# A change to a kernel

A Trainium2 kernel in raw Bass for eight cores. Each change is traced through the code before it is run; then its result is given, and at the end why.

## The inputs

From the reference program:

~~~python
D_MODEL = 2048
BATCH = 1
SEQ = 512
DEPTH = 1
CHUNK = 64
Q_BLOCK = 128
HEAD_DIM = 128
N_HEADS = D_MODEL // HEAD_DIM
A_HEADS = N_HEADS // 4
A_SUB = HEAD_DIM // 2
B_HEADS = N_HEADS // 2
B_KV_HEADS = B_HEADS // 4
WINDOW = 128
W_CHUNKS = WINDOW // CHUNK
C_HEADS = N_HEADS - A_HEADS - B_HEADS
IDX_HEADS = 8
IDX_DIM = 64
TOPK_MAX = 256
NUM_BUCKETS = 32
MAX_DISTANCE = 128
D_FF = 5632
CONV_W = 3
EPS = 1e-6
A_Q = A_HEADS * 2 * A_SUB
A_V = A_HEADS * HEAD_DIM
B_Q = B_HEADS * HEAD_DIM
B_KV = B_KV_HEADS * HEAD_DIM
C_Q = C_HEADS * HEAD_DIM
C_KV = HEAD_DIM
C_IQ = IDX_HEADS * IDX_DIM
IN_SIZES = (A_Q, A_Q, A_V, B_Q, B_KV, B_KV, C_Q, C_KV, C_KV, C_IQ, IDX_DIM, IDX_HEADS)
SPLIT_POINTS = tuple(int(s) for s in np.cumsum(IN_SIZES)[:-1])
D_IN = int(sum(IN_SIZES))
kernel_name = 'hybrid_parallel_heads_chunk_causal_encoder'
_drawn_inputs = setup_inputs
def setup_inputs(seed: int = 0) -> dict:
    key = jax.random.key(seed)
    ks = jax.random.split(key, 24)
    def nrm(k, shape, s):
        return jax.random.normal(k, shape, jnp.float32) * s
    def gain(k, shape):
        return 1.0 + 0.05 * jax.random.normal(k, shape, jnp.float32)
    return {
        'x': nrm(ks[0], (BATCH, SEQ, D_MODEL), 1.0),
        'rel_bias': nrm(ks[1], (NUM_BUCKETS, N_HEADS), 0.3),
        'norm1_g': gain(ks[2], (DEPTH, D_MODEL)),
        'w_in': nrm(ks[3], (DEPTH, D_MODEL, D_IN), D_MODEL ** -0.5),
        'a_q_norm': gain(ks[4], (DEPTH, A_SUB)),
        'a_k_norm': gain(ks[5], (DEPTH, A_SUB)),
        'a_lambda_q1': nrm(ks[6], (DEPTH, A_SUB), 0.1),
        'a_lambda_k1': nrm(ks[7], (DEPTH, A_SUB), 0.1),
        'a_lambda_q2': nrm(ks[8], (DEPTH, A_SUB), 0.1),
        'a_lambda_k2': nrm(ks[9], (DEPTH, A_SUB), 0.1),
        'a_subln': gain(ks[10], (DEPTH, HEAD_DIM)),
        'b_q_norm': gain(ks[11], (DEPTH, HEAD_DIM)),
        'b_k_norm': gain(ks[12], (DEPTH, HEAD_DIM)),
        'b_sinks': nrm(ks[13], (DEPTH, B_HEADS), 0.5),
        'c_q_norm': gain(ks[14], (DEPTH, HEAD_DIM)),
        'c_k_norm': gain(ks[15], (DEPTH, HEAD_DIM)),
        'w_out': nrm(ks[16], (DEPTH, D_MODEL, D_MODEL), D_MODEL ** -0.5),
        'norm2_g': gain(ks[17], (DEPTH, D_MODEL)),
        'w_up': nrm(ks[18], (DEPTH, D_MODEL, 2 * D_FF), D_MODEL ** -0.5),
        'conv_w': nrm(ks[19], (DEPTH, CONV_W, D_FF), CONV_W ** -0.5),
        'conv_b': nrm(ks[20], (DEPTH, D_FF), 0.02),
        'w_down': nrm(ks[21], (DEPTH, D_FF, D_MODEL), D_FF ** -0.5),
    }
def setup_inputs(seed=0):
    import zlib
    import numpy as np
    out = dict(_drawn_inputs(seed))
    spreads = {}
    factors = {'a_q_norm': 2.92,
     'a_lambda_q1': 157.688,
     'a_lambda_k2': 135.146,
     'b_q_norm': 8.0,
     'b_k_norm': 8.0,
     'b_sinks': 8.0,
     'c_q_norm': 8.0,
     'c_k_norm': 8.0,
     'conv_b': 5.46,
     'a_subln': 3.111,
     'a_lambda_k1': 5.055}
    for name, (base, spread) in spreads.items():
        noise = np.random.default_rng([zlib.crc32(name.encode()), seed]).standard_normal(out[name].shape)
        drawn = base * np.exp(spread * noise) if base else spread * noise
        out[name] = __import__('jax').numpy.asarray(drawn.astype(out[name].dtype))
    for name, factor in factors.items():
        out[name] = (out[name] * factor).astype(out[name].dtype)
    return out
~~~

## The kernel

This version passes the check below. Parts that the changes do not touch are left out, as marked.

~~~python
import math
import numpy as np
import concourse.bass as bass
from concourse import mybir
F32 = mybir.dt.float32
F32R = mybir.dt.float32r
ALU = mybir.AluOpType
ACT = mybir.ActivationFunctionType
AX = mybir.AxisListType
CORES = 8
P = 128
SEQ, D = 512, 2048
CHUNK = 64
HD = 128
A_SUB = HD // 2
IDX_HEADS, IDX_DIM = 8, 64
TOPK = 128
BUCKETS = 32
D_FF = 5632
EPS = 1e-6
LAM_INIT = 0.8 - 0.6 * math.exp(0.0)
HIDDEN = -1e30
TAKEN = -(2.0 ** 127)
CONV_W = 3
OWN = SEQ // CORES
ROWS = OWN + CONV_W - 1
TT = SEQ // P
KT = D // P
BLK = 512
COLS = D // BLK
HEADS = D // HD
SUPER = D_FF // BLK
FT = D_FF // P
BIAS_SPAN = 640
B_KEYS = 256
B_SLOT = SEQ - B_KEYS
MAX_DISTANCE = 128
FAR = (SEQ - ROWS + 1 - MAX_DISTANCE) // 4 * 4
B_NEAR = SEQ - 3 * CHUNK
W_IN_BLOCKS = [
    ("ckv", [(3584, 128), (4352, 72), (3712, 128)], (0, 1, 2, 3)),
    ("iq", [(3840, 512)], None),
    ("ak", [(512, 512)], (0, 1, 2, 3)),
    ("aq", [(0, 512)], None),
    ("cq", [(3072, 512)], None),
    ("bkv", [(2560, 512)], (2, 3)),
    ("bq0", [(1536, 512)], None),
    ("bq1", [(2048, 512)], None),
    ("xv", [], None),
    ("av", [(1024, 512)], None),
]
BLOCK = {name: b for b, (name, _, _) in enumerate(W_IN_BLOCKS)}
NORMS = {"ckv": (1, 128), "ak": (8, 64), "bkv": (2, 128), "aq": (8, 64), "cq": (4, 128), "bq0": (4, 128), "bq1": (4, 128)}
G1, G2, PA_Q, PA_K, PB_Q, PB_K, PC_Q, PC_K, PA_SUB, N_PARAMS = 0, 16, 32, 33, 34, 35, 36, 37, 38, 39
GAIN = {"ckv": PC_K, "ak": PA_K, "bkv": PB_K, "aq": PA_Q, "cq": PC_Q, "bq0": PB_Q, "bq1": PB_Q}
Q_HEADS = {"aq": 0, "cq": 12, "bq0": 4, "bq1": 8}
K_PIECES = {"ckv": 1, "ak": 4, "bkv": 2}
HEAD_ORDER = [0, 1, 2, 3, 12, 13, 14, 15, 4, 5, 6, 7, 8, 9, 10, 11]
GROUPS = [HEAD_ORDER[4 * g:4 * g + 4] for g in range(4)]
OUT_GROUPS = [1, 0, 2, 3]
OUT_TILES = [(GROUPS[g][0] + 2 * j, c) for g in OUT_GROUPS[:2] for c in range(COLS) for j in range(2)]
OUT_COLS_AT = len(OUT_TILES)
OUT_TILES += [(GROUPS[g][0] + 2 * j, c) for c in range(COLS) for g in OUT_GROUPS[2:] for j in range(2)]
OUT_COL_TILES = (len(OUT_TILES) - OUT_COLS_AT) // COLS
PAIRS = KT // 2
IN_TILES = PAIRS * len(W_IN_BLOCKS)
CKV_FIRST = 2
IN_ORDER = [(BLOCK["ckv"], j) for j in range(CKV_FIRST)]
for j in range(PAIRS):
    IN_ORDER += [(BLOCK["iq"], j)] + [(BLOCK["ckv"], j + CKV_FIRST)] * (j + CKV_FIRST < PAIRS)
for name in ("aq", "ak", "bkv", "cq", "bq0", "bq1"):
    IN_ORDER += [(BLOCK[name], j) for j in range(PAIRS)]
for j in range(PAIRS):
    IN_ORDER += [(BLOCK["xv"], j), (BLOCK["av"], j)]
TILE_NO = {(W_IN_BLOCKS[b][0], j): i for i, (b, j) in enumerate(IN_ORDER)}
LAST_OF = {b: TILE_NO[name, PAIRS - 1] for name, b in BLOCK.items()}
EVAC_ORDER = sorted(LAST_OF, key=LAST_OF.get)
Q_BANK = {"iq": 7, "aq": 0}
ROW_BLOCKS = {"cq": (0, 7), "bq0": (1, 2), "bq1": (7, 3)}
WIDE_BLOCKS = [BLOCK[name] for name in ROW_BLOCKS]
NARROW = [BLOCK[name] for name in ("iq", "ak", "aq", "bkv")]
XV_BANKS, MIXED_X_RING, AV_BANK = (0, 1), 3, 3
OUT_BANKS, OUT_HALO = (0, 1, 7, 3), 2
UP_BANKS, GATE_BANKS = (7, 2), (0, 1)
XV_AT = TILE_NO["xv", 0]
OUT_AT = IN_TILES
UP_AT = OUT_AT + len(OUT_TILES)
DOWN_AT = UP_AT + 2 * PAIRS * SUPER
DOWN_PAIRS = FT // 2
TILES = DOWN_AT + COLS * DOWN_PAIRS
OUT_PARTS = [(c, slice(c * BLK, (c + 1) * BLK)) for c in range(COLS - 1)]
OUT_PARTS += [(COLS - 1, slice(n, n + BLK // 2)) for n in (D - BLK, D - BLK // 2)]
HI_RING = 5
AHEAD = HI_RING - 1
SOFT_RING, PT_RING, OT_RING = 4, 2, 3
SQ_RING = 8
COL_GROUPS = 4
B_HALF_END = TILE_NO["bkv", PAIRS // 2 - 1] + 1
KEYS_END = LAST_OF[BLOCK["bkv"]] + 1
WIDE_FROM = KEYS_END
HALO = ROWS - OWN
INDEX_END, XQ_BEGIN, A_KEYS_END, C_END, C_SOFT_END, NAT_END, SOFT_END = 32, 37, 50, 62, 65, 54, 73
SPARE_END, MIX_END, A_END = 62, 90, 90
def group_of(f):
    return "a" if f < 4 else "b" if f < 12 else "c"
def width(i):
    return sum(n for _, n in W_IN_BLOCKS[IN_ORDER[i][0]][1]) if i < IN_TILES else BLK
def parts_of(i):
    return 4 if i < IN_TILES and W_IN_BLOCKS[IN_ORDER[i][0]][2] else 2
def program_steps():
    beside = [[] for _ in range(4 * (TILES + 8))]
    def put(at, *new):
        beside[int(4 * at + 1e-6)] += new
    put(4.25, ("bias_copy",))
    for part, at in enumerate((1.25, 3, 6.75, 10)):
        put(at, ("sumsq", part))
    put(11, ("ss",))
    put(12.75, ("rstd1q",))
    put(15.75, ("lam",))
    for name, norm, root, scale, turn, apart in (("ckv", 17, 18.5, 20, 23.5, 0.25), ("ak", 32, 33.75, 36, 38.25, 0.5), ("bkv", 40, 41.5, 44.5, 51.5, 1)):
        b = BLOCK[name]
        for n, t in enumerate(W_IN_BLOCKS[b][2]):
            put(norm + apart * n, ("knorm", b, t))
            put(scale + apart * n, ("kscale", b, t))
        put(root, ("kroot", b))
        for j in range(K_PIECES[name]):
            put(turn + apart * j, ("kturn", b, j))
    put(18, ("iw",))
    for name, norm, scale, turn in (("aq", 27.25, 28.25, 29.25), ("cq", 51.25, 53.25, 55), ("bq0", 58.5, 61, 63), ("bq1", 65.5, 66.75, 67.5)):
        b = BLOCK[name]
        if name in ROW_BLOCKS:
            put(LAST_OF[b] + (1 if name == "bq1" else 1.75), ("evac", b))
        put(norm, ("qnorm", b))
        put(scale, ("qscale", b))
        put(turn, ("qturn", b))
    put(20, ("iqturn",))
    put(22.25, ("ikturn",))
    for h in range(IDX_HEADS):
        put(24.25 + 0.25 * h, ("index", h))
    for r in range(TOPK // 8):
        put(26.5 + 0.3 * r, ("topk", r))
    put(33, ("hide",))
    for n, load, parts in ((0, B_HALF_END, (38, 39)), (1, B_HALF_END, (40, 41)), (2, 44.5, (49, 50)), (3, 48.75, (54, 55)),
                           (4, 58, (63,)), (5, SPARE_END + 0.25, (65.5,))):
        put(load, ("bias_load", n))
        for part, at in enumerate(parts):
            put(at, ("bias_mask", n, part))
    slots = [42, 44, 46, 48, 49.75, 51, 52.25, 56, 57.5, 59, 60.5, 62, 63.25, 63.75, 65, 66, 66.75, 68, 68.75, 69.25, 70, 70.5,
             71.25, MIX_END - 1.75]
    in_slot = GROUPS[0] + [None] * 3 + GROUPS[1] + [None] * 2 + HEAD_ORDER[8:] + [None] * 3
    in_slot = [HEAD_ORDER.index(f) if f is not None else None for f in in_slot]
    for s, at in enumerate(slots):
        for kind, back in (("soft", 1), ("turn", 2), ("scores", 0)):
            if s >= back and in_slot[s - back] is not None:
                put(at, (kind, in_slot[s - back]))
        turned = in_slot[s - 3] if s >= 3 else None
        if turned is not None and turned > 4 and turned % 4 == 3:
            put(at, ("mix", turned // 4))
    put(38.5, ("xq",))
    put(KEYS_END + 0.5, ("pad",))
    for k in range(KT):
        at = XV_AT + k // 2 * 2 + 0.5 * (k % 2)
        put(at - 1, ("xhalf", k))
        put(at + 0.5, ("mixedx", k))
    put(XV_AT, ("probs",))
    put(OUT_AT + 0.5, ("alast",))
    put(OUT_AT + 0.5, ("aones",))
    put(OUT_AT + 1, ("asquare",))
    put(OUT_AT + 2, ("asum",))
    put(OUT_AT + 4, ("aspread",))
    put(OUT_AT + 5, ("ascale",))
    put(MIX_END, ("resid",))
    for c in range(COLS):
        at = OUT_AT + OUT_COLS_AT + OUT_COL_TILES * (c + 1)
        turn = at + 3.25 if c < COLS - 1 else at + 2
        put(at + 1.75, ("osquare", c))
        put(turn, ("xturn", c))
        put(turn + 0.25, ("xgain", c))
    put(UP_AT + 1, ("ohalo",))
    put(UP_AT + 4, ("root2",))
    put(UP_AT + 4, ("hturn",))
    put(UP_AT + 4.5, ("hsum",))
    put(UP_AT + 7, ("dup",))
    put(UP_AT + 7.5, ("root2h",))
    put(UP_AT + 8.5, ("flag",))
    for s in range(SUPER):
        at = UP_AT + 2 * PAIRS * (s + 1)
        put(at + 1.25, ("gturn", s))
        put(at + 2, ("conv", s))
        put(at + 3, ("uturn", s))
        put(at + 4, ("gelu", s))
        put(at + 4.5, ("gate", s))
    for n, (c, _) in enumerate(OUT_PARTS):
        at = DOWN_AT + DOWN_PAIRS * (c + 1)
        put(at + 1.5 if c < COLS - 1 else at - 0.25, ("dfold", n))
    def prepared(i):
        if i >= KEYS_END:
            return []
        if i < IN_TILES and IN_ORDER[i][0] == BLOCK["ckv"]:
            j = IN_ORDER[i][1]
            if j == 0:
                return [("xsplit", 0), ("split", 0), ("xsplit", 1)]
            return [("xsplit", 2 * j), ("xsplit", 2 * j + 1), ("split", i)]
        return [("split", i)]
    steps = [("bias_rows",)]
    for i in range(AHEAD):
        steps += prepared(i)
    for i in range(TILES):
        if i + AHEAD < TILES:
            steps += prepared(i + AHEAD)
        for q in range(4):
            if parts_of(i) == 4:
                steps.append(("mm", i, q))
            elif q % 2 == 0:
                steps.append(("mm", i, q // 2))
            if q == 3:
                if i < XV_AT and IN_ORDER[i][1] == PAIRS - 1 and W_IN_BLOCKS[IN_ORDER[i][0]][0] not in ROW_BLOCKS:
                    steps.append(("evac", IN_ORDER[i][0]))
                elif OUT_AT + OUT_COLS_AT <= i < UP_AT and (i - OUT_AT - OUT_COLS_AT) % OUT_COL_TILES == OUT_COL_TILES - 1:
                    steps.append(("oevac", (i - OUT_AT - OUT_COLS_AT) // OUT_COL_TILES))
                elif UP_AT <= i < DOWN_AT and (i - UP_AT) % (2 * PAIRS) == PAIRS - 1:
                    steps.append(("uevac", (i - UP_AT) // 16))
                elif UP_AT <= i < DOWN_AT and (i - UP_AT) % (2 * PAIRS) == 2 * PAIRS - 1:
                    steps.append(("gevac", (i - UP_AT) // 16))
                elif i >= DOWN_AT and (i - DOWN_AT) % DOWN_PAIRS == DOWN_PAIRS - 1:
                    steps.append(("devac", (i - DOWN_AT) // DOWN_PAIRS))
            steps += beside[4 * i + q]
    return steps
def shared_uses(steps):
    uses, former, at = {}, {}, 0
    banks = [4, 5, 6]
    one = {"ss", "rstd1q", "iw", "kturn", "ikturn", "qturn", "index", "turn", "asum", "aspread", "mix", "xturn", "hturn", "hsum", "dup", "gturn", "uturn", "dfold"}
    for s in steps:
        need = 1 if s[0] in one else 2 if s[0] in ("bias_rows", "iqturn") else 0
        if s[0] == "scores":
            need = 2 if group_of(HEAD_ORDER[s[1]]) == "a" else 1
        for part in range(need):
            b = banks[at % len(banks)]
            uses.setdefault(s, []).append((b, former.get(b), at + 1))
            former[b] = (s, part)
            at += 1
    return uses
def trunk_kernel(nc, xT, xq, w_ckv, w_in, w_q, x_and_v, w_out, w_up, w_down, par_in, conv_in, lam_in, sinks_in, far_in, rel_bias, one_hot,
                 mask_ac, row_flag, out):
    steps = program_steps()
    uses = shared_uses(steps)
    assert uses[("ss",)][0][1] is None
    nth, seen = {}, {}
    for s in steps:
        nth[s] = seen[s[0]] = seen.get(s[0], 0) + 1
    soft_no, count = [], 0
    for f in HEAD_ORDER:
        soft_no.append(count)
        count += 2 if group_of(f) == "a" else 1
    k_norms = [BLOCK[n] for n in ("ckv", "ak", "bkv")]
    q_norms = [BLOCK[n] for n in Q_HEADS]
    evacs_before, total = {}, 0
    for b in EVAC_ORDER:
        tiles = W_IN_BLOCKS[b][2]
        evacs_before[b] = total
        total += len(tiles) if tiles else 1
    full_before, total = [], 0
    for _, _, tiles in W_IN_BLOCKS:
        full_before.append(total)
        total += len(tiles) - 1 if tiles else 0
    normed_by, total = {}, 0
    for b in k_norms:
        total += len(W_IN_BLOCKS[b][2])
        normed_by[b] = total
    at = (nc.sbuf_base + 63) // 64 * 64
    def place(nbytes):
        nonlocal at
        start = at
        at += (nbytes + 31) // 32 * 32
        assert at <= nc.sbuf_usable_end, (at, nc.sbuf_usable_end)
        return start
    def tensor(name, shape, dt, offset):
        return nc.alloc_sbuf_tensor_at(name, [P, *shape], dt, offset=offset)
    TILE = 2 * BLK * 4
    acts_at = place(2 * KT * SEQ * 4)
    hi_at = place(HI_RING * TILE)
    KEYS_SIZE = 26624
    keys_at = place(KEYS_SIZE)
    EARLY_SIZE = (TT * BLK + 2 * SEQ) * 4
    early_at = place(EARLY_SIZE)
    rows_at = place((HEADS + PT_RING * 4) * ROWS * 4 + SEQ * 4)
    natq_at = place(BLK * 4)
    late_at = place(2 * OT_RING * 4 * ROWS * 4)
    pick = tensor("pick", [HALO], F32, place(32))
    ident = tensor("ident", [P], F32, place(P * 4))
    fold = tensor("fold", [P], F32, place(P * 4))
    reverse = tensor("reverse", [ROWS], F32, place(ROWS * 4))
    flip = tensor("flip", [ROWS], F32, place(ROWS * 4))
    ones = tensor("ones", [1], F32, place(32))
    share = tensor("share", [P // COL_GROUPS], F32, place(P // COL_GROUPS * 4))
    minus_half = tensor("minus_half", [32], F32, place(128))
    par = tensor("par", [N_PARAMS], F32, place(N_PARAMS * 4))
    kmask_at = place(SEQ * 4)
    kmask_ac = tensor("kmask_ac", [SEQ], F32, kmask_at)
    conv_par = tensor("conv_par", [FT, 4], F32, kmask_at)
    def column(name, n):
        return tensor(name, [n], F32, place(4 * n))
    ss_x, mean_sq, rstd1, rstd1q, iw = column("ss_x", 4), column("mean_sq", 32), column("rstd1", 4), column("rstd1q", 1), column("iw", 8)
    k_ss, k_rstd, q_ss, q_rstd = column("k_ss", 32), column("k_rstd", 32), column("q_ss", 8), column("q_rstd", 8)
    top8, neg_max, row_sum = column("top8", 8), column("neg_max", 8), column("row_sum", 8)
    sink_exp, inv_sum, sinks, neg_sinks = column("sink_exp", 8), column("inv_sum", 8), column("sinks", 8), column("neg_sinks", 8)
    ratio = column("ratio", 8)
    far_bias = column("far_bias", HEADS)
    lam_sum, lam_exp, neg_lam = column("lam_sum", 2), column("lam_exp", 2), column("neg_lam", 2)
    ss2, ss2_sum, rstd2, flag = column("ss2", 4), column("ss2_sum", 1), column("rstd2", 1), column("flag", 1)
    rstd2g, rstd2_dup, halo_ss = column("rstd2g", 1), column("rstd2_dup", 1), column("halo_ss", 1)
    ring = (nc.sbuf_usable_end - at) // TILE
    raw_at = place(ring * TILE)
    QUARTER, LO_AT = KT * P * 4, KT * SEQ * 4
    HALF_K = KT // 2
    acts_hi = tensor("acts_hi", [2, TT, HALF_K, P], F32R, acts_at)
    acts_lo = tensor("acts_lo", [2, TT, HALF_K, P], F32R, acts_at + LO_AT)
    x_raw = tensor("x_raw", [2, TT, HALF_K, P], F32, acts_at + LO_AT)
    def all_quarters(acts, k, n=1):
        half, first = divmod(k, HALF_K)
        return acts[:, half, :, first, :] if n == 1 else acts[:, half, :, first:first + n, :]
    def quarter(acts, t, k):
        return acts[:, k // HALF_K, t, k % HALF_K, :]
    def both_halves(first, then, half):
        return [acts_at + n * LO_AT + half * LO_AT // 2 + q * QUARTER // 2 for n in range(2) for q in range(first, then)]
    halves = both_halves(2, 3, 0)
    bias = [tensor(f"bias{n}", [2, SEQ], F32, a) for n, a in enumerate(halves)]
    bias_b = [tensor(f"bias_b{n}", [4, B_KEYS], F32, a) for n, a in enumerate((halves[0], raw_at))]
    soft = [tensor(f"soft{n}", [SOFT_RING // 2, SEQ], F32, a + QUARTER // 2) for n, a in enumerate(halves)]
    soft_b = tensor("soft_b", [SOFT_RING, B_KEYS], F32, halves[0] + QUARTER // 2)
    def slots(start, end):
        return [start + n * TILE for n in range((end - start) // TILE)]
    X2_AT = early_at + 4096 - KT * ROWS * 4
    assert X2_AT >= keys_at + 24576 and early_at == keys_at + KEYS_SIZE
    late_slot = slots(late_at, late_at + 2 * OT_RING * 4 * ROWS * 4)
    ring_slots = slots(raw_at, raw_at + ring * TILE)
    half_ends = [TILE_NO["ak", PAIRS // 2 * (half + 1) - 1] + 1 for half in range(2)]
    gated_from = {keys_at + n * TILE: UP_AT + 16 * 4 * n + 16 for n in range(3)}
    SPARE = ring_slots[0]
    wide_places = [(half_ends[half], a, TILES) for half in range(2) for a in both_halves(0, 1, half)]
    wide_places += [(KEYS_END, hi_at + n * TILE, TILES) for n in (1, 3)]
    wide_places += [(KEYS_END + 1, a, TILES) for a in both_halves(2, 3, 1)]
    wide_places += [(end, a, min(gated_from.get(b, TILES) for b in (a, a + TILE))) for end, a in ((A_KEYS_END, keys_at), (A_END, keys_at + 2 * TILE))]
    wide_places += [(C_SOFT_END, halves[1], TILES), (SOFT_END, halves[0], TILES)]
    single_places = [(INDEX_END, early_at + 2 * TILE, TILES), (NAT_END, early_at + TILE, TILES), (C_END, keys_at + 4 * TILE, TILES),
                     (MIX_END, keys_at + 5 * TILE, TILES), (SOFT_END, SPARE, TILES), (UP_AT, hi_at, TILES)]
    qT = tensor("qT", [HEADS, ROWS], F32, rows_at)
    pT_at = rows_at + HEADS * ROWS * 4
    MIX = 2 * 4 * ROWS * 4
    mixed = [tensor(f"mixed{n}", [2, 4, ROWS], F32, a) for n, a in enumerate((late_at + KT * ROWS * 4, pT_at))]
    assert 2 * OT_RING * 4 * ROWS * 4 >= KT * ROWS * 4 + MIX and PT_RING * 4 * ROWS * 4 >= MIX
    iq_stack = tensor("iq_stack", [IDX_HEADS, ROWS], F32R, pT_at)
    selection = tensor("selection", [SEQ], F32, pT_at + PT_RING * 4 * ROWS * 4)
    squares_first = tensor("squares_first", [BLK], F32, pT_at)
    squares_then = tensor("squares_then", [BLK], F32, pT_at + PT_RING * 4 * ROWS * 4)
    resid = tensor("resid", [D], F32, rows_at)
    kT_a = tensor("kT_a", [4, SEQ], F32, keys_at)
    MIXED_X_AT = keys_at + 8192 + TT * 4 * ROWS * 4
    assert MIXED_X_AT + MIXED_X_RING * 4 * ROWS * 4 <= keys_at + 16384
    mixed_a = tensor("mixed_a", [TT, 4, ROWS], F32, keys_at + 8192)
    probs_hi = tensor("probs_hi", [TT, 4, ROWS], F32R, late_at)
    probs_lo = tensor("probs_lo", [TT, 4, ROWS], F32R, keys_at + 8192)
    x_hi = tensor("x_hi", [2, TT, P], F32R, early_at)
    mixed_x = tensor("mixed_x", [MIXED_X_RING, 4 * ROWS], F32, MIXED_X_AT)
    a_squares = tensor("a_squares", [4 * ROWS], F32, MIXED_X_AT)
# ... lines 366 to 387 left out
    PAD = HALO * (COLS - 1)
# ... lines 389 to 399 left out
    def take(i, address, done, landing):
        slot_of.append(address)
        wait_of.append(done)
        landing_of.append(landing)
        used[address] = used.get(address, 0) + (landing == address)
        use_of.append(used[landing])
    for i in range(WIDE_FROM):
        address, done = free[i]
        take(i, address, done, address)
        if address not in late_slot or len(free) <= XQ_BEGIN:
            free.append((address, i + 1))
    left = {a: done for a, done in free[WIDE_FROM:] if a in ring_slots}
    wide_places += [(max(left[a], left[a + TILE]), a, TILES) for a in ring_slots[1::2]]
    single_places.append((left[SPARE], SPARE, SPARE_END))
    for i in range(WIDE_FROM, TILES, 2):
        double = min(p for p in wide_places if i + 2 <= p[2])
# ... lines 416 to 421 left out
        else:
            done, address, end = double
            apart = i + 2 == TILES
            for n in range(2):
                take(i + n, address + n * TILE, done, address + n * TILE * apart)
            wide_places.remove(double)
            wide_places.append((i + 2, address, end))
    w_raw = {a: tensor(f"w_raw{n}", [2, BLK], F32, a) for n, a in enumerate(used)}
    w_two = {a: tensor(f"w_two{n}", [4, BLK], F32, a) for n, a in enumerate(sorted({p[1] for p in wide_places}))}
    def tile_of(i):
        first = 2 * (slot_of[i] != landing_of[i])
        wide = i >= WIDE_FROM and landing_of[i] in landing_of[i - 1:i] + landing_of[i + 1:i + 2]
        return w_two[landing_of[i]][:, first:first + 2, :] if wide else w_raw[slot_of[i]][:]
    split_slots = list(dict.fromkeys(slot_of[:KEYS_END] + slot_of[XV_AT:OUT_AT:2]))
    w_lo = {a: tensor(f"w_lo{n}", [2, BLK], F32R, a) for n, a in enumerate(split_slots)}
    bank = [nc.alloc_psum_tensor(f"bank{b}", [P, BLK], F32) for b in range(8)]
    bias_dram = nc.dram_tensor("bias_dram", (HEADS, BIAS_SPAN), F32, kind="Internal").ap()
    def sem(name):
        return nc.alloc_semaphore(name)
# ... lines 441 to 454 left out
    hi_ready, lo_ready, pair_done, in_full, in_evac, shared_full = (sem("hi_ready"), sem("lo_ready"), sem("pair_done"), sem("in_full"),
                                                                   sem("in_evac"), sem("shared_full"))
# ... lines 457 to 476 left out
    def emptied(step, part):
# ... lines 478 to 482 left out
        if kind == "iqturn":
            return iq_ready, part + 1
        if kind == "turn" and step[1] < 4:
            return a_turned, step[1] + 1
        if kind == "turn":
            return pT_ready, step[1] - 3
        return {"ss": ss_taken, "rstd1q": rstd1q_ready, "iw": iw_ready, "kturn": k_turned, "ikturn": ik_ready, "qturn": q_turned, "index": relu_ready,
                "mix": oT_ready, "asum": a_summed, "aspread": a_ready, "xturn": x2_ready, "hturn": halo_x2_ready, "hsum": halo_summed, "dup": rstd2_dup_ready, "gturn": conv_ready,
                "uturn": act_ready, "dfold": out_ready}[kind], n
    def mixed_part(g, k):
        return mixed[k // 2 if g == 1 else g - 2][:, k % 2]
    def x_half(k, tile):
        return tile.rearrange("p a (b d) -> p (a b) d", b=2)[:, :, P * (k % 2):P * (k % 2 + 1)]
    def wide(ap):
        return ap.bitcast(F32)
    def heads4(b):
        return bank[b][:, 0:4 * ROWS].rearrange("p (j r) -> p j r", j=4)
    def over(ap, n, size):
        return ap.rearrange("p (n a) -> p n a", a=1).to_broadcast([ap.shape[0], n, size])
    def norm_source(step):
        b = step[1]
        g, w = NORMS[W_IN_BLOCKS[b][0]]
        if step[0] == "qnorm":
            return natq[0:ROWS, 0:g * w], (g, w), q_ss[0:ROWS, 0:g]
        return nat[:, step[2], 0:g * w], (g, w), k_ss[:, step[2] * g:(step[2] + 1) * g]
    def every_head(rows, heads, size):
        return rows.rearrange("p (a s) -> p a s", a=1).to_broadcast([ROWS, heads, size])
# ... lines 510 to 512 left out
    B_FIRST = soft_no[8]
    def soft_rows(a):
        return soft_b[:, a % SOFT_RING, :] if a >= B_FIRST else soft[a % SOFT_RING // 2][:, a % 2, :]
    LAST_FIRST = ("qnorm", BLOCK["cq"])
    def squares_of(step):
        return squares_first if norm_no[step] <= norm_no[LAST_FIRST] else squares_then
    norm_no = {s: n for n, s in enumerate(s for s in steps if s[0] in ("knorm", "qnorm"))}
    def tiles_evacuated(b, n=None):
        tiles = W_IN_BLOCKS[b][2]
        return evacs_before[b] + (n + 1 if n is not None else len(tiles) if tiles else 1)
# ... lines 523 to 525 left out
    def _(sp):
        def load_tile(i):
            b, j = IN_ORDER[i]
            if wait_of[i]:
                sp.wait_ge(pair_done, wait_of[i])
            sp.dma_start(w_raw[slot_of[i]][:, :, 0:width(i)], w_in[NARROW.index(b) * PAIRS + j] if b else w_ckv[j]).then_inc(raw_in[landing_of[i]], 16)
        def load_two(i):
            sp.wait_ge(pair_done, max(wait_of[i:i + 2]))
            if i < XV_AT:
                src = w_q[(i - WIDE_FROM) // 2]
            elif i < OUT_AT:
                src = x_and_v[(i - XV_AT) // 2]
            elif i < UP_AT:
                src = w_out[(i - OUT_AT) // 2]
# ... lines 540 to 556 left out
        for i in range(1, TILE_NO["iq", PAIRS - 1] + 1):
            b, j = IN_ORDER[i]
            if b == BLOCK["ckv"]:
                sp.dma_start(all_quarters(x_raw, 2 * j, 2), xT[j]).then_inc(x_in[j], 16)
            load_tile(i)
# ... lines 562 to 576 left out
    def _(pool):
# ... lines 578 to 580 left out
        def linked(ins):
            nonlocal chain
            ins.then_inc(pool_chain, 1)
            chain += 1
        def settle():
            pool.wait_ge(pool_chain, chain)
        def diagonal(out_ap, n, base, step):
            linked(nc.gpsimd.affine_select(out=out_ap, in_=out_ap, compare_op=ALU.not_equal, fill=1.0, base=base,
                                           pattern=[[step, n]], channel_multiplier=1))
# ... lines 590 to 602 left out
        def inverse_root(out_ap, sums, n, ready):
            rows, cols = sums.shape
            first = OWN if sums.shape[0] == HALO else 0
            scratch = mean_sq[first:first + rows, 0:cols]
            linked(nc.gpsimd.tensor_scalar(scratch, sums, 1.0 / n, EPS, ALU.mult, ALU.add))
            settle()
            nc.gpsimd.tensor_tensor(out_ap, scratch, minus_half[first:first + rows, 0:cols], ALU.pow).then_inc(ready, 1)
            ready_at[ready] = ready_at.get(ready, 0) + 1
            pool.wait_ge(ready, ready_at[ready])
        ready_at = {}
        pool.wait_ge(consts, 1)
        for step in steps:
# ... lines 615 to 639 left out
            elif kind == "bias_load":
# ... lines 641 to 644 left out
                else:
                    pool.wait_ge(pair_done, SPARE_END if step[1] == 5 else B_HALF_END)
                src = bass.AP(tensor=bias_dram.tensor, offset=f0 * BIAS_SPAN + near, ap=[[1, ROWS], [BIAS_SPAN, heads], [1, SEQ - near]])
                pool.dma_start(dst[:, :, near - s0:], src).then_inc(bias_loaded[step[1]], 16)
# ... lines 649 to 670 left out
            elif kind == "resid":
                pool.wait_ge(pair_done, MIX_END)
                pool.dma_start(resid[0:OWN, :], xq[0:OWN, :]).then_inc(resid_loaded, 16)
                pool.wait_ge(q_turned, len(q_norms))
# ... lines 675 to 687 left out
    def _(act):
        def copy(dst, src, ready=None, scale=1.0):
            ins = nc.scalar.activation(dst, src, ACT.Copy, scale=scale)
            if ready is not None:
                ins.then_inc(ready, 1)
        for step in steps:
# ... lines 694 to 715 left out
            elif kind == "lam":
                act.wait_ge(lam_summed, 1)
                nc.scalar.activation(lam_exp[:], lam_sum[:], ACT.Exp).then_inc(lam_exped, 1)
            elif kind == "evac":
                b = step[1]
                name, _, tiles = W_IN_BLOCKS[b]
                last = LAST_OF[b] + 1
                if name in ROW_BLOCKS:
                    act.wait_ge(q_turned, q_norms.index(b))
# ... lines 725 to 739 left out
                for m, t in enumerate(tiles):
                    if m < len(tiles) - 1:
                        act.wait_ge(in_full, full_before[b] + m + 1)
                    else:
                        act.wait_ge(pair_done, last)
                    scale, acc = rstd1[:, t:t + 1], bank[t]
                    if name == "ckv":
                        copy(nat[:, t, 0:192], acc[:, 0:192], None, scale)
                        copy(nat[:, t, 192:256], acc[:, 128:192], None, scale)
                        if t == TT - 1:
                            copy(nat[:, t, 256:264], acc[:, 192:200], None, scale)
                        copy(v_c[:, t, :], acc[:, 200:328], in_evac, scale)
                    elif name == "ak":
                        copy(nat[:, t, :], acc[:], in_evac, scale)
                    else:
                        copy(nat[:, t, 0:256], acc[:, 0:256], None, scale)
                        copy(v_b[:, t - 2, :], acc[:, 256:512], in_evac, scale)
            elif kind in ("knorm", "qnorm"):
                src, (g, w), _ = norm_source(step)
# ... lines 759 to 767 left out
                nc.scalar.activation(squares_of(step)[0:src.shape[0], 0:g * w], src, ACT.Square,
                                     scale=rstd1q[0:ROWS, :] if kind == "qnorm" else 1.0).then_inc(squares_ready, 1)
            elif kind == "kturn":
                _, b, j = step
                name = W_IN_BLOCKS[b][0]
                act.wait_ge(shared_full, shared_value)
                act.wait_ge(par_ready, 1)
                if name == "bkv":
                    copy(kT_b[:, j, :], bank[shared][:, 0:B_KEYS], k_turned, par[:, PB_K:PB_K + 1])
                else:
                    copy(kT_c[:] if name == "ckv" else kT_a[:, j, :], bank[shared][:], k_turned, par[:, GAIN[name]:GAIN[name] + 1])
            elif kind == "qturn":
                name = W_IN_BLOCKS[step[1]][0]
# ... lines 781 to 791 left out
            elif kind == "index":
                h = step[1]
                act.wait_ge(shared_full, shared_value)
                if h >= 2:
                    act.wait_ge(scored, h - 1)
                nc.scalar.activation(relu[0:ROWS, h % 2, :], bank[shared][0:ROWS, :], ACT.Relu, scale=IDX_DIM ** -0.5).then_inc(relu_ready, 1)
            elif kind == "soft":
                f = HEAD_ORDER[step[1]]
                m = B_KEYS if group_of(f) == "b" else SEQ
                a0 = soft_no[step[1]]
                for a in range(a0, a0 + (2 if group_of(f) == "a" else 1)):
                    act.wait_ge(logits_ready, a + 1)
                    s, c = soft_rows(a)[0:ROWS, 0:m], slice(a % 8, a % 8 + 1)
                    ins = nc.scalar.activation(s, s, ACT.Exp, bias=neg_max[0:ROWS, c], scale=-1.0, accum_out=row_sum[0:ROWS, c])
                    if group_of(f) == "b":
                        ins = nc.scalar.activation(sink_exp[0:ROWS, c], sinks[0:ROWS, f - 4:f - 3], ACT.Exp, bias=neg_max[0:ROWS, c])
                    ins.then_inc(exp_ready, 1)
            elif kind == "turn" and step[1] >= 4:
                m = step[1]
                g = m // 4
# ... lines 812 to 817 left out
                for k in range(0, kts, 2):
                    copy(mixed[k // 2 if g == 1 else g - 2][:, :, m % 4, :], heads4(shared)[:, k:k + 2, :], pT_ready if k == kts - 2 else None)
            elif kind == "probs":
                act.wait_ge(a_turned, 4)
                act.wait_ge(pair_done, XV_AT)
                for t in range(0, TT, 2):
                    copy(probs_hi[:, t:t + 2], mixed_a[:, t:t + 2], probs_hi_ready)
            elif kind == "xhalf":
                k = step[1]
                i = XV_AT + k // 2 * 2
                act.wait_ge(raw_in[landing_of[i]], 16 * use_of[i])
                if k >= 2:
                    act.wait_ge(mixed_x_full, k - 1)
                copy(x_hi[:, k % 2], x_half(k, tile_of(i)), x_half_hi)
            elif kind == "mixedx":
                k = step[1]
                act.wait_ge(mixed_x_full, k + 1)
                if k >= MIXED_X_RING:
                    act.wait_ge(pair_done, XV_AT + k - MIXED_X_RING + 1)
                copy(mixed_x[:, k % MIXED_X_RING, :], bank[XV_BANKS[k % 2]][:, 0:4 * ROWS], mixed_x_ready, par[:, G1 + k:G1 + k + 1])
            elif kind == "asquare":
# ... lines 839 to 869 left out
            elif kind == "conv":
# ... lines 871 to 875 left out
                for j in range(4):
                    cp = conv_par[:, 4 * s + j, :]
                    ins = nc.scalar.activation(conv[:, j, :], heads4(g_bank)[:, j, 0:OWN], ACT.Identity, scale=cp[:, 2:3], bias=cp[:, 3:4])
                ins.then_inc(conv_begun, 1)
            elif kind == "gelu":
# ... lines 881 to 900 left out
    def _(dve):
        chain = 0
        def linked(ins):
            nonlocal chain
            ins.then_inc(dve_chain, 1)
            chain += 1
        def settle():
            dve.wait_ge(dve_chain, chain)
        v = nc.vector
        for step in steps:
# ... lines 911 to 927 left out
            elif kind == "xq":
                dve.wait_ge(pair_done, XQ_BEGIN + 1)
                own = slice(P - ROWS, P)
                v.tensor_tensor(xq_own.rearrange("p (h k) r -> p h k r", h=2), wide(acts_hi[:, :, TT - 1, :, own]), wide(acts_lo[:, :, TT - 1, :, own]), ALU.add).then_inc(xq_ready, 1)
            elif kind == "evac" and W_IN_BLOCKS[step[1]][0] in ROW_BLOCKS:
                name = W_IN_BLOCKS[step[1]][0]
                own, halo = (bank[b] for b in ROW_BLOCKS[name])
                edge = natq[OWN:ROWS, :]
                dve.wait_ge(q_turned, q_norms.index(step[1]))
                dve.wait_ge(pair_done, LAST_OF[step[1]] + 1)
                linked(v.tensor_copy(edge, halo[0:HALO, :]))
                dve.wait_ge(own_copied, list(ROW_BLOCKS).index(name) + 1)
# ... lines 940 to 952 left out
            elif kind == "lam":
                for col, scale in ((PA_Q, -A_SUB ** -0.5), (PB_Q, -HD ** -0.5), (PC_Q, -HD ** -0.5)):
                    v.tensor_scalar(par[:, col:col + 1], par[:, col:col + 1], scale, None, ALU.mult)
                v.tensor_scalar(par[:, PA_SUB:PA_SUB + 1], par[:, PA_SUB:PA_SUB + 1], 1.0 - LAM_INIT, None, ALU.mult).then_inc(par_ready, 1)
                dve.wait_ge(lam_loaded, 32)
# ... lines 958 to 1023 left out
            elif kind == "scores":
# ... lines 1025 to 1033 left out
                for sub, (b, _, full) in enumerate(uses[step]):
# ... lines 1035 to 1037 left out
                    if before is not None:
                        dve.wait_ge(shared_full, uses[("turn", before)][0][2])
                    dve.wait_ge(shared_full, full)
                    v.tensor_tensor_reduce(s, bank[b][0:ROWS, 0:keys], biases, 1.0, first, ALU.add, ALU.min, neg_max[0:ROWS, c]).then_inc(logits_ready, 1)
            elif kind == "soft":
# ... lines 1043 to 1055 left out
                else:
# ... lines 1057 to 1063 left out
                    v.tensor_scalar(s0, s0, inv_sum[0:ROWS, c:c + 1], None, ALU.mult).then_inc(probs_ready, 1)
            elif kind == "probs":
                for t in range(0, TT, 2):
                    dve.wait_ge(probs_hi_ready, t // 2 + 1)
                    v.tensor_tensor(probs_lo[:, t:t + 2], mixed_a[:, t:t + 2], wide(probs_hi[:, t:t + 2]), ALU.subtract).then_inc(probs_split, 1)
            elif kind == "xhalf":
                k = step[1]
                i = XV_AT + k // 2 * 2
                dve.wait_ge(x_half_hi, k + 1)
                v.tensor_tensor(x_half(k, w_lo[slot_of[i]][:]), x_half(k, tile_of(i)), wide(x_hi[:, k % 2]), ALU.subtract).then_inc(x_half_split, 1)
            elif kind == "turn" and step[1] < 4:
                dve.wait_ge(shared_full, shared_value)
                v.tensor_tensor(mixed_a[:, :, step[1], :], heads4(shared), over(rstd1[:], TT, ROWS), ALU.mult).then_inc(a_turned, 1)
# ... lines 1077 to 1168 left out
    def _(pe):
        acc_emptied = {}
        def fresh(b):
            if b in acc_emptied:
                pe.wait_ge(*acc_emptied[b])
        def three(o, l_hi, l_lo, r_hi, r_lo, start, stop):
            nc.tensor.matmul(o, l_hi, r_hi, start=start, stop=False)
            nc.tensor.matmul(o, l_hi, r_lo, start=False, stop=False)
            return nc.tensor.matmul(o, l_lo, r_hi, start=False, stop=stop)
        def loaded(i, part):
            if part and i == TILES - 1:
                pe.wait_ge(last_half_in, 16)
            elif part == 0:
                pe.wait_ge(raw_in[landing_of[i]], 16 * use_of[i])
        def two_halves(i, b, lhs, first, last):
            for k in range(2):
                loaded(i, k)
                ins = nc.tensor.matmul(bank[b][OWN * k:OWN * (k + 1), :], lhs(k), tile_of(i)[:, k, :], start=first, stop=last)
            ins.then_inc(pair_done, 1)
        def own_rows(i, b, first, last, own_of):
            loaded(i, 0)
            for k in range(2):
                ins = nc.tensor.matmul(bank[b][OWN * k:OWN * (k + 1), :], own_of(k), tile_of(i)[:, k, :], start=first, stop=last)
            return ins
        def halo_rows(i, b, first, last, halo_of):
            for n in range(2):
                for k in range(2):
                    stationary = halo_of(n, k)
                    at = P // COL_GROUPS * (2 * n + k)
                    ins = nc.tensor.matmul(bank[b][at:at + stationary.shape[-1], :], stationary, tile_of(i - 1 + n)[:, k, :], start=first, stop=last)
                ins.then_inc(pair_done, 1)
        def rows_pair(i, part, product, b, first, last, emptied_by):
            k = part
            if part == 0:
                pe.wait_ge(lo_ready, i + 1)
                if first:
                    fresh(b)
                    acc_emptied[b] = emptied_by
            ins = product(k, w_hi[:, i % HI_RING, k, :], w_lo[slot_of[i]][:, k, :], first and k == 0, last and k == 1)
            if part == 1:
                ins.then_inc(pair_done, 1)
        def mixed_values(j):
            pe.wait_ge(mixed_x_ready, 2 * j + 2)
            if j == 0:
                fresh(AV_BANK)
                acc_emptied[AV_BANK] = (a_copied, 1)
            values = tile_of(XV_AT + 2 * j + 1)
            for k in range(2):
                for h in range(4):
                    cols = slice(ROWS * h, ROWS * (h + 1))
                    ins = nc.tensor.matmul(bank[AV_BANK][:, cols], values[:, k, HD * h:HD * (h + 1)],
                                           mixed_x[:, (2 * j + k) % MIXED_X_RING, cols], start=j == k == h == 0, stop=j == PAIRS - 1 and k == 1 and h == 3)
                ins.then_inc(pair_done, 1)
        def mm(i, part):
            if XV_AT <= i < OUT_AT:
                j, values = divmod(i - XV_AT, 2)
                if values:
                    if j and part == 0:
# ... lines 1227 to 1255 left out
                    def product(k, hi, lo, start, stop):
                        return three(bank[Q_BANK[name]][0:ROWS, :], quarter(acts_hi, TT - 1, 2 * j + k)[:, P - ROWS:],
                                     quarter(acts_lo, TT - 1, 2 * j + k)[:, P - ROWS:], hi, lo, start, stop)
# ... lines 1259 to 1276 left out
            elif i < UP_AT:
# ... lines 1278 to 1282 left out
                pe.wait_ge(*((oT_ready, g) if g else (a_ready, 1)))
                turn, turns = 2 * at + m % 4 // 2, HEADS // 2
                if turn == 0:
                    fresh(OUT_BANKS[c])
                    acc_emptied[OUT_BANKS[c]] = (resid_ready, c + 1)
                own_rows(i, OUT_BANKS[c], turn == 0, turn == turns - 1, lambda k: oT[:, at % OT_RING, m % 4 + k, :])
                if turn % 2:
                    if i == OUT_AT + 1:
                        fresh(OUT_HALO)
# ... lines 1292 to 1328 left out
        def transpose_rows(b, src, n, rows=ROWS):
            for j in range(n):
                ins = nc.tensor.transpose(bank[b][:, j * rows:(j + 1) * rows], src[0:rows, j * P:(j + 1) * P], ident[0:rows, 0:rows])
            return ins
        with_consts = False
        for step in steps:
# ... lines 1335 to 1405 left out
            elif kind == "scores":
                f = HEAD_ORDER[step[1]]
                grp = group_of(f)
                if step[1] % 4 == 0:
                    name = {0: "aq", 1: "cq", 2: "bq0", 3: "bq1"}[step[1] // 4]
                    pe.wait_ge(q_turned, nth[("qturn", BLOCK[name])])
                    keys_of = {"a": "ak", "b": "bkv", "c": "ckv"}[grp]
                    pe.wait_ge(k_turned, nth[("kturn", BLOCK[keys_of], K_PIECES[keys_of] - 1)])
                for sub, (b, former, _) in enumerate(uses[step]):
# ... lines 1415 to 1418 left out
                    nc.tensor.matmul(bank[b][0:ROWS, 0:keys.shape[-1]], qT[r, f, :], keys, start=True, stop=True).then_inc(shared_full, 1)
            elif kind == "turn":
                kts = 2 if group_of(HEAD_ORDER[step[1]]) == "b" else TT
                pe.wait_ge(probs_ready, n)
# ... lines 1423 to 1471 left out
def masks(core):
    slot = np.arange(SEQ)[None, :]
    row = np.arange(ROWS)[:, None]
    first = OWN * (core + 1) - SEQ
    chunk_of_key, chunk_of_row = (slot + first) // CHUNK, (SEQ - 1 - row + first) // CHUNK
    seen = (slot + first >= 0) & (chunk_of_key <= chunk_of_row)
    hide = np.float32(HIDDEN)
    mask_ac = np.where(seen, np.float32(0), hide).astype(np.float32)
    flag = np.where(np.arange(ROWS) < (OWN if core == 0 else ROWS), 1.0, 0.0).astype(np.float32)[:, None]
    return mask_ac, flag
def bucket_one_hot():
    rel = np.arange(BIAS_SPAN) - (SEQ - 1)
    half, exact = BUCKETS // 2, BUCKETS // 4
    n = np.abs(rel)
    ratio = np.log(np.maximum(n, 1).astype(np.float32) / np.float32(exact)) / np.float32(math.log(MAX_DISTANCE / exact))
    large = np.minimum(exact + (ratio * np.float32(half - exact)).astype(np.int32), half - 1)
    bucket = (rel > 0) * half + np.where(n < exact, n, large)
    return (bucket[None, :] == np.arange(BUCKETS)[:, None]).astype(np.float32)
def kernel(**inputs):
# ... lines 1491 to 1494 left out
    def tiles(w):
        return w.reshape(-1, 2, P, w.shape[-1]).transpose(0, 2, 1, 3)
    def block_cols(b):
        return np.concatenate([a["w_in"][:, c:c + n] for c, n in W_IN_BLOCKS[b][1]], axis=1)
# ... lines 1499 to 1501 left out
    def two_by_two(w):
        return w.reshape(-1, 2, P, 2, BLK).transpose(0, 2, 1, 3, 4).reshape(-1, P, 4, BLK)
    def gain(name):
        v = a[name]
        return (np.concatenate([v, v]) if len(v) < P else v).reshape(-1, P).T
# ... lines 1507 to 1522 left out
    for core in range(CORES):
# ... lines 1524 to 1537 left out
    args = [nc.dram_tensor(f"in_{n}", in_maps[0][n].shape, F32, kind="ExternalInput").ap() for n in names]
    args.append(nc.dram_tensor("out", (OWN, D), F32, kind="ExternalOutput").ap())
# ... lines 1540 to 1543 left out
~~~

## The check

Each version is built for the chip and then run in the instruction-level simulator with its race detector on. The run must end, and the outputs must be finite and agree with the reference within bounds. A version can fail by a data race, a semaphore race, a deadlock, NaN or inf, wrong values, a read of memory that it has not written, or a refusal by the build. The simulator fills memory that was never written with NaN and refuses most reads of bytes that still belong to an earlier tile.

## Change 1, to the kernel above

~~~diff
--- before.py
+++ after.py
@@ -99,8 +99,8 @@
 KEYS_END = LAST_OF[BLOCK["bkv"]] + 1
 WIDE_FROM = KEYS_END
 HALO = ROWS - OWN
-INDEX_END, XQ_BEGIN, A_KEYS_END, C_END, C_SOFT_END, NAT_END, SOFT_END = 32, 37, 50, 62, 65, 54, 73
-SPARE_END, MIX_END, A_END = 62, 90, 90
+INDEX_END, XQ_BEGIN, A_KEYS_END, C_END, C_SOFT_END, NAT_END, SOFT_END = 32, 37, 50, 62, 64, 54, 70
+SPARE_END, MIX_END, A_END = 62, 90, 86
 def group_of(f):
     return "a" if f < 4 else "b" if f < 12 else "c"
 def width(i):
@@ -117,7 +117,7 @@
     put(11, ("ss",))
     put(12.75, ("rstd1q",))
     put(15.75, ("lam",))
-    for name, norm, root, scale, turn, apart in (("ckv", 17, 18.5, 20, 23.5, 0.25), ("ak", 32, 33.75, 36, 38.25, 0.5), ("bkv", 40, 41.5, 44.5, 51.5, 1)):
+    for name, norm, root, scale, turn, apart in (("ckv", 17, 18.5, 20, 23.75, 0.25), ("ak", 32, 33.75, 36, 38.25, 0.5), ("bkv", 40, 41.5, 44.5, 51.5, 1)):
         b = BLOCK[name]
         for n, t in enumerate(W_IN_BLOCKS[b][2]):
             put(norm + apart * n, ("knorm", b, t))
@@ -126,10 +126,10 @@
         for j in range(K_PIECES[name]):
             put(turn + apart * j, ("kturn", b, j))
     put(18, ("iw",))
-    for name, norm, scale, turn in (("aq", 27.25, 28.25, 29.25), ("cq", 51.25, 53.25, 55), ("bq0", 58.5, 61, 63), ("bq1", 65.5, 66.75, 67.5)):
+    for name, norm, scale, turn in (("aq", 27.25, 28.25, 29.25), ("cq", 52.25, 53.75, 55.25), ("bq0", 58.5, 61, 63), ("bq1", 65.5, 66.75, 67.5)):
         b = BLOCK[name]
         if name in ROW_BLOCKS:
-            put(LAST_OF[b] + (1 if name == "bq1" else 1.75), ("evac", b))
+            put(LAST_OF[b] + {"cq": 3.25, "bq0": 1.75, "bq1": 1}[name], ("evac", b))
         put(norm, ("qnorm", b))
         put(scale, ("qscale", b))
         put(turn, ("qturn", b))
@@ -145,8 +145,8 @@
         put(load, ("bias_load", n))
         for part, at in enumerate(parts):
             put(at, ("bias_mask", n, part))
-    slots = [42, 44, 46, 48, 49.75, 51, 52.25, 56, 57.5, 59, 60.5, 62, 63.25, 63.75, 65, 66, 66.75, 68, 68.75, 69.25, 70, 70.5,
-             71.25, MIX_END - 1.75]
+    slots = [42, 44, 46, 48, 49.75, 51, 52.25, 56, 57.5, 59, 60.5, 62, 63.25, 63.75, 65, 65.75, 66.5, 67.5, 68, 68.5, 69, 69.75,
+             70.5, MIX_END - 1.75]
     in_slot = GROUPS[0] + [None] * 3 + GROUPS[1] + [None] * 2 + HEAD_ORDER[8:] + [None] * 3
     in_slot = [HEAD_ORDER.index(f) if f is not None else None for f in in_slot]
     for s, at in enumerate(slots):
@@ -160,9 +160,9 @@
     put(KEYS_END + 0.5, ("pad",))
     for k in range(KT):
         at = XV_AT + k // 2 * 2 + 0.5 * (k % 2)
-        put(at - 1, ("xhalf", k))
+        put(at - 1.25, ("xhalf", k))
         put(at + 0.5, ("mixedx", k))
-    put(XV_AT, ("probs",))
+    put(XV_AT - 0.9, ("probs",))
     put(OUT_AT + 0.5, ("alast",))
     put(OUT_AT + 0.5, ("aones",))
     put(OUT_AT + 1, ("asquare",))
~~~

### Trace

1. The diff, in order.
 - C_SOFT_END 65→64 changes the release of `halves[1]` (bias1, soft1). SOFT_END 73→70 changes `halves[0]` and SPARE. A_END 90→86 changes `keys_at + 2 * TILE`.
 - The ckv `kturn` moves 23.5→23.75.
 - cq `qnorm`/`qscale`/`qturn` move to 52.25/53.75/55.25, and the cq `evac` moves 48.75→50.25.
 - Slots 15 to 22 move earlier: 65.75, 66.5, 67.5, 68, 68.5, 69, 69.75, 70.5.
 - `xhalf` moves 0.25 earlier. `probs` moves from 64 to 63.1, which `int(4*at + 1e-6)` makes 252, so 63.0.

2. Tile numbers. ckv and iq take 0-15, aq 16-23, ak 24-31, bkv 32-39, cq 40-47, bq0 48-55, bq1 56-63. XV_AT=64, OUT_AT=80, UP_AT=112. Two-part tiles issue `mm(i,0)` before position i.0 and `mm(i,1)` before i.5.

3. SOFT_END=70 against the last B head: does a load overwrite soft_b before PE has transposed it? `in_slot[20]` is step 15; its turn is at slot 22, position 70.5. Taken naively, pair_done 70 means tile 69 is over, which would come too early. The counter lags here. `mixed_values(j)` increments once per k, and `mixedx` waits `XV_AT + k - MIXED_X_RING + 1` for value product k-3, so only value products count after 64. The call sits under `if j and part == 0`; the argument is left out. Its name and `alast` fit j-1: tile 67 gives 66, tile 69 gives 68, tile 71 gives 70. `mm(71,0)` is issued after position 70.5. The Trainium skill on TensorE states that matmuls start and end in program order, so the count 70 covers the turn. With the old slot at 71.25 it would not have; slot and constant move together. SPARE (bias_b1) is last read by scores at slot 20, which precede exp, probs_ready and that turn. This closes, given the j-1 argument.

4. C_SOFT_END=64. C heads are softmax rows 8-11; rows 10 and 11 lie in soft[1]. Step 7, the last C head, is `in_slot[10]`; its turn is at slot 12, 63.25. That lies between `mm(63,0)` and `mm(63,1)`. `halo_rows(63)` raises pair_done to 63 and 64. If it runs in part 1, the turn is ahead of count 64. If it runs in part 0, a load into `halves[1]` is not ordered with the transposes. Lines 1227 to 1255, which choose the part, are left out. This stays open. Bias1 itself is read only up to the C scores at 60.5, ahead in the same chain.

5. A_END=86. The place is keys_at+8192 to +16384. It holds mixed_a/probs_lo (4224 bytes) and mixed_x/a_squares (3168 bytes). Last known readers on PE: `mixed_values(7)` at about 80.5 and `asum` at 82, reading a_squares. Out tile 85 raises the count to 86 after both in PE order, as `halo_rows` runs on odd turns. The old 90 also implied a_ready, because head group 0 starts at tile 88 with `a_ready`; 86 does not. Does `ascale` at 85 read this region? The A output copied by `asquare` has its destination in left-out lines, and the ascale body is left out too. No printed tensor for it lies there: mixed_a and probs_lo feed the xv products, and a_squares feeds asum. This also stays open.

6. `probs` at 63.0 on ACT waits `pair_done, XV_AT`. Can this stop PE before count 64? Between here and tile 63's end PE runs `qturn` bq0 (63.0) and turn 7 (63.25). `qturn` was put earlier in the same list, so ACT has it ahead of probs. Turn 7 needs probs_ready, from DVE soft at slot 11 (62), after ACT soft at 62. Both precede. Scores at 63.75 come after `mm(63,1)`. DVE blocks on probs_hi_ready at 63.0, but bias_mask (4,0) at 63 is a Pool step. No cycle appears. probs_hi still waits for count 64 before writing late_at, and mixed[0] starts at late_at+4224, exactly where probs_hi ends.

7. `xhalf`: k=0 at 62.75, k=1 at 63.25, k=2 at 64.75, k=3 at 65.25, k=15 at 77.25.
 - k=2 waits mixed_x_full 1, raised around `mm(64,0)`. k=3 waits 2, from `mm(64,1)`. k=15 waits 14, from product 13 at `mm(76,1)`, before 76.5. Every wait has its producer ahead.
 - k=0 waits the load of tile 64. Even if that came late, turn 7 and `mm(63,1)` need no later ACT step.
 - x_hi takes the first 4096 bytes of early_at; nat there is finished after kturn bkv at 52.5. Writes to x_hi[k%2] remain behind mixed_x_full.

8. Slots. Slot 17 (67.5) scores step 12, the first bq1 head. `qturn` bq1 is also at 67.5 but put first, so PE and ACT both reach it before the scores. qscale is at 66.75, bias_mask 5 at 65.5, both ahead. Slot 13 (63.75) is unchanged. mix for steps 8-11 moves to slot 19, 68.5; turn 11 is at slot 18, 68. Turn 12 at slot 19 (written into mixed[1]) comes after mix 1 at 63.75. The order soft, turn, scores inside a slot is unchanged. `shared_uses` is recomputed from the steps, so bank counts follow.

9. cq. `evac` at 50.25 reads banks 0 and 7. Bank 7 is next started at tile 56, bank 0 at 64. qnorm 52.25, qscale 53.75, qturn 55.25 precede scores at 56. natq is next written by bq0's evac, which waits q_turned. squares_first at pT_at is used at 52.25; mixed[1] is first written by turn 4 at 59. `LAST_FIRST` is still the cq norm, after all knorms. Closed.

10. ckv `kturn` at 23.75 now comes after `evac` aq, emitted at q == 3 of tile 23. ACT waits pair_done 24 first; `mm(23,1)` precedes kturn on PE. It still falls between ikturn (22.25) and index 0 (24.25), so the shared-bank rotation is unchanged.

11. Weighing. No certain fault is visible. The riskiest new access is the load into halves[0] at count 70, closed by the lagging value-product count in `mm(71,0)`. Two open orderings rest on left-out lines: the part in which `halo_rows(63)` runs, and what `ascale` reads. If either is bad, the failure would be a data race on a weight load. The exact agreement of 70 with 70.5 and the lagging count suggests the other constants were derived with the same care. The forecast is a pass, with a data race as the alternative.

Verdict before the run: it passes the check (chance of passing: 73 in 100).

### Result

The version failed with a data race.

~~~text
RaceCondition: Single-core race (core 0)
WRITE(w_two5_198) without proper synchronization with prior op READ(bias1_92) which is DVE instruction #202, but this WRITE is only synchronized with DVE instructions through #201. The current op is SDMA packets on HWDGE queue of SP (qSPDynamicHW) engines 0,1,2,3,4,5,6,7,8,9,10,11,12,13,14,15 (#87 on engine 0).
Prior Instruction I-1972 : DVE TENSOR_TENSOR_REDUCE_ADD_MIN wait:S[shared_full]>=43 out=[dt.float32@soft1_96_set+512:[[1024, 66], [1, 512]], dt.float32@neg_max_70_set+3:[[8, 66], [1, 1]]] in=[dt.float32@bank4_set:[[512, 66], [1, 512]], dt.float32@bias1_92_set+512:[[1024, 66], [1, 512]], 300000000000000000000000000000000000000, 1] isa_opcode=174 verify=True op_name=TENSOR_TENSOR_REDUCE_ADD_MIN rd1_en=True subdim=0 shape=CustomDveShape.TTSS imm2=0.0 row=2 perf_max=0 stateful=False 
Current Instruction I-379 :  SP DMACopy wait:S[pair_done]>=64 out=[dt.float32@w_two5_198_set:[[2048, 128], [1, 2048]]] in=[dt.float32@in_w_out_set+2621440:[[2048, 128], [1, 2048]]] queue=qSPDynamicHW mode=Copy oob_is_err=True cce_op=AluOpType.bypass single_packet=False ant_dge_precooked=True  update:S[raw_in40]+=16
~~~

## Trying a fix

Step 4's open case is the fault: `pair_done>=64` guards the `w_two5` load into `halves[1]`, but DVE #202, the score of `a`=11 reading `bias1`, is not ordered before that count, and turn 7, which reads `soft1`, comes at 63.25. Count 64 precedes it, so `C_SOFT_END` is set to 65 here, counted after that turn.

~~~diff
--- before.py
+++ after.py
@@ -100,5 +100,5 @@
 WIDE_FROM = KEYS_END
 HALO = ROWS - OWN
-INDEX_END, XQ_BEGIN, A_KEYS_END, C_END, C_SOFT_END, NAT_END, SOFT_END = 32, 37, 50, 62, 64, 54, 70
+INDEX_END, XQ_BEGIN, A_KEYS_END, C_END, C_SOFT_END, NAT_END, SOFT_END = 32, 37, 50, 62, 65, 54, 70
 SPARE_END, MIX_END, A_END = 62, 90, 86
 def group_of(f):
~~~

Count 65 comes from the first value product, which PE issues after turn 7; that turn waits for `probs_ready`, so DVE's score and softmax are finished. `SOFT_END` at 70 still falls behind turn 15. The changed release may alter slot choices. A second race could remain at `A_END` 86, since `ascale` and its source are left out and the first race may have hidden it; a pass is more likely. Chance of passing: 82 in 100.

The patched version passed the check.

The pass confirms that count 65 closes the race that stopped the failing version; it was not run on a chip, and it does not test `A_END` at 86 alone. The patch cures the fault and takes back one constant of the change: the load into `halves[1]` waits for a value product again. Keeping 64 and placing the turn of slot 12 before `mm(63,0)` is another place to mend.

## Why change 1 failed

A wait on a count covers only what its producer had done or waited for when it raised that count. The rule comes from the code and the message. In the starting kernel, count 65 came only after tile 63, so it lay behind the turn's wait on `probs_ready`. A chip has the same hole: the DMA may overwrite `soft1` before the transposes read it. That damage was not run.

The trace in hindsight. Step 4 found the exact place: "If it runs in part 0, a load into `halves[1]` is not ordered with the transposes." It left this open, and step 11 turned it into a pass because another constant agreed with its slot. Step 11 also named the load into `halves[0]` as the riskiest new access; the reported load goes into `halves[1]`.

Printed code leaned towards part 0. `rows_pair` takes a `part`, while `own_rows` and `halo_rows` take none, and `halo_rows` raises both counts of a pair in one call. The message settles it: a wait for count 64 reaches DVE only through #201, so that count was raised before turn 7's wait on `probs_ready`. The new 64 is also the last count of tile 63, while the unmoved turn lies inside that tile.

Step 4 also passed too lightly over the `bias1` read: "ahead in the same chain". An earlier position in the step list does not order a DVE read before a PE count. The late turn is one link between them, and it too hangs on the part in which `halo_rows(63)` runs, so the read fell under the same open question.

The second doubt, `A_END` at 86 in step 5, remains in the patched version, and the simulator accepted it. The lagging count in step 3 holds by recount, given its j-1 reading.

To carry over. When a buffer's release count is lowered, find the PE call that raises exactly that count and check that the last PE reader, and a PE wait that covers the last reader on any other engine, directly or through a chain of waits, stand before that call. If they share a tile, settle which part raises the count before closing the point.
